# A change to a kernel

A Trainium2 kernel in raw Bass. Each change is traced through the code before it is run; then its result is given, and at the end why.

## The inputs

From the reference program:

~~~python
D_MODEL = 1024
BATCH = 1
SEQ = 512
DEPTH = 2
GRID_W = 64
N_MEM = 256
EPS = 1e-6
POOL_WIDTH = D_MODEL // 2
POOL_GROUPS = 4
POOL_GROUP_W = POOL_WIDTH // POOL_GROUPS
POOL_WINDOWS = (2, 4, 8, 16)
MLA_HEADS = 8
MLA_NOPE = 64
MLA_ROPE = 32
MLA_V = 64
MLA_QK = MLA_NOPE + MLA_ROPE
Q_LORA = D_MODEL // 4
KV_LORA = D_MODEL // 8
ROPE_THETA = 10000.0
Q_BLOCK = 128
W_IN_EVEN = POOL_WIDTH + Q_LORA + KV_LORA + MLA_ROPE
MIX_EVEN = POOL_WIDTH + MLA_HEADS * MLA_V
NA_HEADS = 16
NA_HEAD_DIM = 64
NA_KH = 8
NA_KW = 16
NA_WIDTH = NA_HEADS * NA_HEAD_DIM
MEM_HEADS = 4
MEM_HEAD_DIM = D_MODEL // MEM_HEADS
D_FF = 4 * D_MODEL
CTX_LEN = 256
N_RET_HEADS = 4
RET_HEAD_DIM = 128
N_GLA_HEADS = 4
GLA_KEY_DIM = 64
GLA_VAL_DIM = 128
GLA_GATE_RANK = 16
GLA_GATE_NORM = 16.0
D_FF_2 = 4 * D_MODEL
CHUNK = 64
ROPE_BASE = 10000.0
LN2 = 0.6931471805599453
RET_W = N_RET_HEADS * RET_HEAD_DIM
GLA_K = N_GLA_HEADS * GLA_KEY_DIM
GLA_V = N_GLA_HEADS * GLA_VAL_DIM
MIX_W = RET_W + GLA_V
def setup_inputs(seed=0):
    out = dict(first_inputs(seed))
    for name, value in second_inputs(seed + 1).items():
        if name != "x":
            out[name + "_2"] = value
    return out
def setup_inputs(seed=0):
    import zlib
    import numpy as np
    out = dict(_drawn_inputs(seed))
    spreads = {}
    factors = {'mix_norm_g': 4.163,
     'xattn_norm_g': 8.0,
     'mem_q_g': 8.0,
     'mem_tok_norm_g': 8.0,
     'mem_k_g': 8.0,
     'pool_scale': 4.696,
     'q_lora_g': 8.0,
     'kv_lora_g': 8.0,
     'mla_q_g': 8.0,
     'mla_k_g': 8.0,
     'na_q_g': 8.0,
     'na_k_g': 8.0,
     'na_rpb': 7.082,
     'ctx_2': 2.776,
     'norm1_g_2': 8.0,
     'gla_gate_b_2': 8.0,
     'gla_norm_g_2': 28.604,
     'norm2_g_2': 8.0,
     'final_g_2': 7.203}
    for name, (base, spread) in spreads.items():
        noise = np.random.default_rng([zlib.crc32(name.encode()), seed]).standard_normal(out[name].shape)
        drawn = base * np.exp(spread * noise) if base else spread * noise
        out[name] = jnp.asarray(drawn.astype(out[name].dtype))
    for name, factor in factors.items():
        out[name] = (out[name] * factor).astype(out[name].dtype)
    return out
~~~

## The kernel

This version passes the check below. Parts that the changes do not touch are left out, as marked.

~~~python
from contextlib import ExitStack
import concourse.bass as bass
import numpy as np
from concourse import mybir
F = mybir.dt.float32
R = mybir.dt.float32r
ALU = mybir.AluOpType
ACT = mybir.ActivationFunctionType
AX = mybir.AxisListType.X
EPS = 1e-6
S, C, D = 512, 256, 1024
NEG = -1.0e30
# ... lines 13 to 33 left out
        self.eng, self.ins = eng, ins
    def then_inc(self, *label):
        g = self.eng
        g.n += 1
        if self.ins is not None:
            self.ins.then_inc(g.sem, 1)
        g.name(label, g.sem, g.n)
class Transfer:
    def __init__(self, eng, ins):
        self.eng, self.ins = eng, ins
    def then_inc(self, sem, *label):
        g = self.eng
        g.sent[id(sem)] = g.sent.get(id(sem), 0) + 16
        if self.ins is not None:
            self.ins.then_inc(sem, 16)
        g.name(label, sem, g.sent[id(sem)])
class Engine:
    def __init__(self, e, sem, counts):
        self.e, self.sem, self.counts, self.n, self.seen, self.sent = e, sem, counts, 0, {}, {}
    def name(self, label, sem, value):
        if label:
            assert self.counts.get(label, (sem, value))[1] == value, label
            if self.e is None:
                assert label not in self.counts, label
                self.counts[label] = (sem, value)
    def wait_ge(self, *label):
        if label and self.e is None:
            return
        sem, value = self.counts[label] if label else (self.sem, self.n)
        if self.seen.get(id(sem), 0) < value:
            self.seen[id(sem)] = value
            if self.e is not None:
                self.e.wait_ge(sem, value)
    def matmul(self, o, l, r, start, stop):
        return Issued(self, self.e and self.e.matmul(o, l, r, start=start, stop=stop, skip_group_check=True))
    def transpose(self, o, i, ident):
        return Issued(self, self.e and self.e.transpose(o, i, ident))
    def activation(self, o, i, f, **kw):
        return Issued(self, self.e and self.e.activation(o, i, f, **kw))
# ... lines 73 to 75 left out
    def tensor_tensor(self, o, a, b, op):
        return Issued(self, self.e and self.e.tensor_tensor(o, a, b, op))
    def tensor_scalar(self, o, a, s1, s2, op0, op1=None):
        if op1 is None:
            return Issued(self, self.e and self.e.tensor_scalar(o, a, s1, None, op0))
        return Issued(self, self.e and self.e.tensor_scalar(o, a, s1, s2, op0, op1))
# ... lines 82 to 93 left out
    def dma_start(self, dst, src):
        return Transfer(self, self.e and self.e.dma_start(dst, src))
# ... lines 96 to 99 left out
        self.bank, self.ps, self.t0, self.n, self.opens = bank, ps, t0, n, opens
# ... lines 101 to 107 left out
        self.pairs, self.tiles = [], []
# ... lines 109 to 114 left out
def program(nc, A, out):
    ctx = ExitStack()
    def sem(name):
        return ctx.enter_context(nc.semaphore(name))
    s_pe, s_act, s_dve, s_sp, s_pool = sem("pe_done"), sem("act_done"), sem("dve_done"), sem("sp_done"), sem("pool_done")
# ... lines 120 to 125 stand in the diff
    s_bounce = sem("bounce_written")
    s_mla = sem("mla_tables_landed")
    s_rope, s_kr = sem("rope_landed"), sem("key_rope_landed")
    s_ctx = sem("ctx_landed")
    s_ret = [sem("ret_rope_landed0"), sem("ret_rope_landed1")]
    s_drel = [sem("ret_distance_landed0"), sem("ret_distance_landed1")]
    s_up = [sem("gate_up_landed0"), sem("gate_up_landed1")]
    s_out = sem("out_written")
    s_away, s_back = [sem("x_away0"), sem("x_away1")], [sem("x_back0"), sem("x_back1")]
    s_caway, s_cback = sem("ctx_away"), sem("ctx_back")
    s_gaway = [[sem(f"gates_away{l}{g}") for g in range(2)] for l in range(2)]
    s_gback = [[sem(f"ret_gate_back{l}{h}") for h in range(4)] for l in range(2)]
    s_mback = [sem("gla_gates_back0"), sem("gla_gates_back1")]
# ... lines 139 to 141 left out
    def place(shape, dt=F, offset=None):
        names[0] += 1
        n = int(np.prod(shape[1:])) * 4
        if offset is None:
            offset, at[0] = at[0], at[0] + (n + 31) // 32 * 32
        assert offset + n <= end, (shape, offset, n, end)
        return nc.alloc_sbuf_tensor_at(f"t{names[0]}", shape, dt, offset=offset)
    class Area:
        def __init__(self, base, top=end):
            self.at, self.top = base, top
        def __call__(self, shape, dt=F):
# ... lines 153 to 156 left out
    class AreaPair:
        def __init__(self, a, top, b):
            self.a, self.top, self.b = a, top, b
        def __call__(self, shape, dt=F):
# ... lines 161 to 163 left out
    X = place([128, 8, S])
    YB = at[0]
    Y = place([128, 4096])
# ... lines 167 to 170 left out
    STG = [place([128, 2048]) for _ in range(2)]
    HLbase = [at[0], at[0] + 16384]
    HL = [place([128, 2, 2048], R) for _ in range(2)]
    CST = place([128, CN])
    VEC = place([128, VN])
    MOD = [place([128, 48, 2]) for _ in range(2)]
    GM = place([128, 4, 8])
    SIL = place([128, 8, 2])
    LG = place([128, 48])
    SQ = [place([128, S]) for _ in range(2)]
    RS = [place([128, S]) for _ in range(2)]
# ... lines 182 to 188 stand in the diff
    D1 = DYN + 2 * 8 * (S + C) * 4
    D1S = DYN + 2 * 8 * S * 4
    P = [ctx.enter_context(nc.psum_tensor(f"ps{i}", [128, 512], F)) for i in range(8)]
    def cst(name, rows_=128, cols=None):
        o = COFF[name]
        w = dict(CSTS)[name] if cols is None else cols
        return CST[0:rows_, o:o + w]
    def vec(name, i=0, n=1, rows_=128):
        o = VOFF[name] + i
        return VEC[0:rows_, o:o + n]
# ... lines 199 to 263 left out
    U = Tiles()
    bl = cols(A["w_mem_kv"], range(0, 2048, 256))
    U.kvk = [feat(bl[b], two(b), ctx_only) for b in range(4)]
    U.kvv = [toks(bl[4 + b], [4, 5]) for b in range(4)]
    U.mix_out, U.mq, U.mo, U.ff = {}, {}, {}, {}
# ... lines 269 to 280 left out
        U.mix_out[l] = [feat(i, two(b), lat) for b, i in enumerate(cols(w, q4))]
        U.mq[l] = [feat(i, two(b), lat) for b, i in enumerate(cols(A["w_mem_q"][l], q4))]
        U.mo[l] = [feat(i, two(b), lat) for b, i in enumerate(cols(A["w_mem_o"][l], q4))]
        U.ff[l] = mlp(A["w_ff1"][l], A["w_ff2"][l], lat)
    U.rq, U.rk, U.rv, U.rg, U.gq, U.gk, U.kt, U.gv, U.gg, U.gd, U.out2r, U.out2, U.ff2 = ({} for _ in range(13))
# ... lines 286 to 288 left out
        U.rg[l] = [feat(bl[b], two(b), [s]) for s in segs for b in range(2)]
        U.gg[l] = [feat(bl[2 + b], two(b), segs) for b in range(2)]
        U.gd[l] = feat(bl[4], [0], both, [128])
        U.gk[l] = feat(bl[5], [0, 1], both)
        U.kt[l] = toks(bl[5], list(range(6)))
        U.gq[l] = feat(bl[6], [0, 1], segs)
        U.gv[l] = [toks(bl[7 + b], list(range(6))) for b in range(2)]
        U.rq[l] = [feat(bl[9 + b], two(b), segs) for b in range(2)]
        U.rk[l] = [feat(bl[11 + b], two(b), both) for b in range(2)]
        U.rv[l] = [toks(bl[13 + b], list(range(6))) for b in range(2)]
        setno[0] = 0
        w = A["w_out_2"][l]
        U.out2r[l] = [single(block(w, 0, 4, 512 * b, 512), list(range(4 * b, 4 * b + 4)), segs) for b in range(2)]
        U.out2[l] = [feat(block(w, 4, 4, 0, 512), [0, 1, 2, 3], segs)] + by_stream(block(w, 4, 4, 512, 512), [4, 5, 6, 7], segs)
        U.ff2[l] = mlp(A["w_mlp1_2"][l], A["w_mlp2_2"][l], segs)
    mod_steps = [s for s in range(32) if s % 4 != 1 or s < 5 or s > 21][:24]
# ... lines 305 to 316 left out
    ar = Area(D1)
# ... lines 318 to 322 left out
    ar = Area(D1S)
# ... lines 324 to 327 left out
    E0.R, E0.U, E0.U2 = [ar([128, S + 32]) for _ in range(4)], ar([128, S + 32]), ar([128, S + 32])
    E0.PW, E0.RQ, E0.RQS, E0.NRQ = ar([128, 4, 128]), ar([128, 64]), ar([128, 64]), ar([128, 64])
    ar = Area(pt, pt + 16384)
    E0.CQ, E0.CKV, E0.KR, E0.KSQ, E0.SN = ar([128, 2, S]), ar([128, S]), ar([128, S]), ar([128, S]), ar([128, S])
    E0.WKV = ar([128, 1024])
    ar = Area(HRbase := DYN, D1S)
    E0.QF, E0.KX = ar([128, 8, S]), ar([128, 8, S])
    spare = U.pool[1].i % 2
    E0.SB = [place([128, 4, S], F, HLbase[spare] + 8192 * i) for i in range(2)]
    E0.QROPE = place([128, 2, S], F, STGbase[spare])
    E0.KRR = RS[0]
    ar = Area(D1S)
    O1 = Tiles()
    O1.M = place([128, 2, 8, S], R, ar.at)
    O1.Q, O1.K, O1.V = ar([128, 8, S]), ar([128, 8, S]), ar([128, 4, D])
    O1.SB = [ar([128, 4, 256]) for _ in range(2)]
    O1.PT = [ar([128, 2, S]) for _ in range(2)]
    O1.BT = [ar([128, 272]) for _ in range(2)]
    O1.BE = [ar([128, 512]) for _ in range(2)]
    O1.MASK, O1.RCOL = ar([128, 512]), ar([128, 4])
    O1.EPQ, O1.EPR = (O1.SB[i][:, 0:2, :].rearrange("p a b -> p (a b)") for i in range(2))
    ar = Area(D1S)
    MA = Tiles()
    MA.Q, MA.M = place([128, 8, S], F, ar.at), ar([128, 2, 8, S], R)
    MA.SB = [ar([128, 4, 256]) for _ in range(2)]
    MA.PT = [ar([128, 2, S]) for _ in range(2)]
    def ff_area(T, with_ada):
        ar = Area(DYN + 2 * 8 * T * 4)
        f = Tiles()
        f.HID = [ar([128, 2, 4, T], R) for _ in range(2)]
# ... lines 358 to 366 stand in the diff
    T = S + C
    ar = Area(D1)
    H = Tiles()
    H.Q, H.K, gqk = ar([128, 4, T]), ar([128, 4, T]), ar.at
    H.GQ, H.GK, H.MG = ar([128, 2, T]), ar([128, 2, T]), place([128, 4, T], F, gqk)
    H.RG = [place([128, S], F, ar.at + 2048 * i) for i in range(3)]
    H.KT = ar([128, 6, 256])
    H.GV, H.DT, H.UP, H.DEC = ar([128, 6, 512]), ar([33, T]), ar([33, 512]), ar([128, 2, 12])
    ar = Area(HRbase, D1)
    H.G, H.QD, H.KI = ar([128, 6, 256]), ar([128, 2, T]), ar([128, 2, T])
    H.KE, H.STT, H.O = ar([128, 6, 256]), ar([128, 2, 12, 128]), ar([128, 4, T])
    ar = Area(XB, YB)
    H.V, H.GT = ar([128, 6, 512]), [ar([128, S]) for _ in range(2)]
    ar = Area(YB, YB + 8192)
    H.DR, H.SC = ar([128, XR]), ar([128, S])
    H.RH = place([128, 2, 4, T], R, D1)
    ar = Area(YB + 8192, YB + 16384)
    H.CT, H.GS = ar([128, XR]), [ar([128, 256]) for _ in range(2)]
    ar = Area(D1)
    XN = ar([128, 8, S])
    OT = [ar([128, D]) for _ in range(4)]
# ... lines 388 to 451 left out
    def mixed_units(l):
# ... lines 453 to 458 left out
        for x, u in enumerate(g):
            out_ += [("ret", v) for v in r[y:len(r) * (x + 1) // n]] + [("gla", u)]
            y = min(len(r), len(r) * (x + 1) // n)
            out_ += [("out", ("product" if v[0] == "p" else "add", int(v[1]))) for v in behind.get(u, "").split()]
        return out_
        return out_
# ... lines 465 to 470 stand in the diff
            for label in free[b]:
                pe.wait_ge(*label)
        def weights(u):
# ... lines 474 to 510 left out
        def square_sum(key, bank, n, ks, buf, count=8):
            for k in ks:
# ... lines 513 to 515 left out
                pe.matmul(P[bank][:, 0:n], cst("ones"), buf[k % 2][:, 0:n], k == 0, k == count - 1).then_inc(
                    "sumsq", key, k)
            free[bank] = [("rs", key)]
        def last_sums(key, segs):
            for s, n in segs:
# ... lines 521 to 523 left out
                for k in (6, 7):
                    pe.wait_ge("square", (key, s), k)
                    pe.matmul(P[6 + s][:, 0:n], cst("ones"), (SQ, SQC)[s][k % 2][:, 0:n], False, k == 7).then_inc("sumsq", (key, s), k)
# ... lines 527 to 546 left out
        def head_sum(key, bank, ones_, n, rows_, bufs):
            opening(bank)
            for j, b in enumerate(bufs):
                pe.wait_ge("hsq", key, j)
                pe.matmul(P[bank][0:rows_, 0:n], ones_, SQ[b][0:rows_, 0:n], j == 0, j == len(bufs) - 1).then_inc(
                    "hss", key, j)
            free[bank] = [("rs", key)]
        def attention(key, nh, nk, scores, sc_ready, sbanks, tbanks, vw, vm, dst, sb, pt, prep):
# ... lines 555 to 568 left out
            for h in range(-1, nh + 1):
                for q in range(4):
# ... lines 571 to 580 left out
                    if h > 0 and q < vm:
                        g, m = h - 1, q
                        bk = 4 + (g + m) % 2
                        r0, r1, _ = dst(g, m)
# ... lines 585 to 596 left out
        def project_out(us, x, ready_k, key=None, segs=()):
# ... lines 598 to 602 left out
                stream_by_stream(us[1:], x, ready_k, key, segs)
        def feed_forward(ff, tiles, x, ready_k, key, segs, l=None):
            f1, f2 = ff
            step = [0]
# ... lines 607 to 626 stand in the diff
                    if l is not None and u is f1[0][0]:
                        last_sums(f"ff{l}", [(0, S)])
                    modulate()
            up(0)
# ... lines 631 to 643 left out
        for k in range(8):
            bk = k % 4
            opening(bk)
            for i in range(2):
                ins = pe.transpose(P[bk][:, 128 * i:128 * i + 128], K0.MIN[i][:, 128 * k:128 * k + 128], cst("ident"))
            ins.then_inc("memT", k)
            free[bk] = [("memT_out", k)]
        square_sum(("mem", 0), 6, C, range(8), SQ)
# ... lines 652 to 675 left out
        pe.matmul(P[7][64:96, :], cst("perm96")[64:96, 64:96], E0.KR[64:96, :], True, True).then_inc("krot")
        free[7] = [("krt",)]
# ... lines 678 to 707 left out
        free[6] = [("rs", "mlar")]
# ... lines 709 to 861 left out
        square_sum(("n1_0", 1), 7, C, range(8), SQC)
        for l in range(2):
            hybrid_tensor(pe, l, feature, tokens, square_sum, opening, free, normed, project_out, feed_forward)
        for i in range(4):
            for part in range(2):
                bk = 2 * (i % 2) + part
                opening(bk)
                for k in range(4):
                    kk = 4 * part + k
                    pe.wait_ge("nlo", "fin", kk, 0)
                    ins = pe.transpose(P[bk][:, 128 * k:128 * k + 128], XN[:, kk, 128 * i:128 * i + 128], cst("ident"))
                ins.then_inc("outT", i, part)
                free[bk] = [("out_part", i, part)]
    def hybrid_tensor(pe, l, feature, tokens, square_sum, opening, free, normed, project_out, feed_forward):
        nkey, segs, tasks = f"n1_{l}", segs_of(l), ret_tasks(l)
        x = normed(nkey)
        def turn(m):
# ... lines 879 to 883 left out
            pe.wait_ge("ret_rope", l)
            pe.matmul(P[bk][:, :], cst("perm2d"), src, True, True).then_inc("rot", l, m)
            free[bk] = [("rotv", l, m)]
# ... lines 887 to 892 stand in the diff
        for u in U.gv[l]:
            tokens(u, HR2, x)
        for b, u in enumerate(U.rq[l] + U.rk[l]):
# ... lines 896 to 920 left out
        def values(y):
# ... lines 922 to 926 left out
            pe.matmul(P[ob][:, 0:n], H.V[:, i, 128 * h:128 * h + 128], SQ[y % 2][:, 0:n], first, last).then_inc("rpv", l, y)
            if last:
                free[ob] = [("fcopy", l, h, int(q0 > 0))]
        def ret(u):
# ... lines 931 to 936 left out
            elif u[0] == "mean":
# ... lines 938 to 941 left out
                pe.matmul(P[bk][:, 0:n], cst("ones"), TMP[z][:, 0:n], True, True).then_inc("fmean", l, h, z)
                free[bk] = [("fcentre", l, h, z)]
            elif u[0] == "var":
# ... lines 945 to 948 left out
                pe.matmul(P[bk][:, 0:n], cst("ones"), RS[z][:, 0:n], True, True).then_inc("sumsq", ("fin", l, h, z), 0)
# ... lines 950 to 1058 left out
    def scalar(act):
        done = [-1]
# ... lines 1061 to 1118 left out
        def early_root(key, s, n, bank=None):
# ... lines 1120 to 1123 left out
        def norm(key, streams, hr, hr_free, cols=None, only=(0, 1), middle={}):
# ... lines 1125 to 1158 left out
        def raise_tile(key, gain, k, after, cols=None):
            act.wait_ge(*after)
            if cols is None:
                act.activation(HR1[:, 0, k, :], X[:, k, :], ACT.Copy, scale=vec(gain, k)).then_inc("nhi", key, k, 0)
            else:
# ... lines 1164 to 1166 left out
                act.activation(v, X[:, k, :], ACT.Copy, scale=vec(gain, k)).then_inc("nv", key, k, 0)
                act.wait_ge("nv", key, k, 0)
                act.activation(blocked(HR1[:, 0, k, :]), cols(v), ACT.Copy).then_inc("nhi", key, k, 0)
        def attention(key, nh, nk, sbanks, tbanks, scale, biased, vm, dst, out_hr, sb, pt, prep):
            kts = nk // 128
            def copies(h, c):
                for x in range(c * kts, c * kts + kts):
                    kt, qt = x // 4, x % 4
                    if qt == 3:
# ... lines 1176 to 1178 left out
                        act.activation(pt[h % 2][:, kt, :], P[tbanks[(h * kts + kt) % len(tbanks)]][:, :], ACT.Copy).then_inc(
                            "pt", key, h, kt)
            for h in range(-1, nh + 1):
                for q in range(4):
# ... lines 1183 to 1196 left out
                    if h > 0 and q < vm:
# ... lines 1198 to 1200 left out
                        act.activation(out_hr[r0:r1, 0, k, 0:S], P[4 + (g + m) % 2][r0:r1, :], ACT.Copy).then_inc(
# ... lines 1202 to 1208 left out
        def project_out(us, key, streams, gain=None):
# ... lines 1210 to 1216 left out
                        square_of(key, v.s, dst, n, t.m, ("ev", u.n, t.m, z))
                        if v.s == 1 and t.m == 5:
                            early_root(key, 0, S)
# ... lines 1220 to 1225 stand in the diff
                if l is not None and s - 1 in mod_steps:
                    b = mod_steps.index(s - 1)
# ... lines 1228 to 1239 stand in the diff
                        act.wait_ge("ev", u.n, t.m, 0)
                        act.activation(TMP[x][:, :], TMP[x][:, :], ACT.Square).then_inc("sqr", key, j, t.m, 0)
                        if j >= 2:
                            act.wait_ge(*whole(f2[j - 2][1]))
                        act.wait_ge("sqr", key, j, t.m, 0)
                        act.activation(tiles.HID[j % 2][:, 0, t.m, :], TMP[x][:, :], ACT.Copy).then_inc("hidden_hi", key, j, t.m, 0)
            def up(j):
                if l is not None:
                    return up_late(j)
                for u in f1[j]:
                    start(u)
                    for t in u.tiles:
                        for z, v in enumerate(t.views):
# ... lines 1253 to 1265 left out
                            act.activation(hid, tb, ACT.Copy).then_inc("hidden_hi", key, j, t.m, v.s)
                            tmp_free[x] = ("hidden", key, j, t.m, v.s)
            tmp_free = {x: ("nlo", nkey, 7, len(streams) - 1) if l is None else None for x in range(2)}
            up(0)
            for j in range(8):
                if j < 7:
# ... lines 1272 to 1277 stand in the diff
                    if j == 7:
                        if l is not None:
                            rs_free[0] = ("ev", f1[7][1].n, 3, 0)
# ... lines 1281 to 1289 left out
        for k in range(0, 8, 2):
            act.wait_ge("memT", k)
            act.activation(K0.MT[:, k, :], P[k % 4][:, 0:C], ACT.Copy).then_inc("memT_out", k)
        act.wait_ge("eps")
        squares_of(("mem", 0), SQ, K0.MT, C, range(8), lambda k: ("memT_out", k))
# ... lines 1295 to 1301 stand in the diff
        act.wait_ge("lg_1m")
        act.activation(LG[:, 32:48], LG[:, 16:32], ACT.Ln).then_inc("lg_ln")
        for b, u in enumerate(U.kvk):
# ... lines 1305 to 1307 left out
            act.activation(X[:, k, :], P[6][:, :], ACT.Copy).then_inc("xT_out", k)
# ... lines 1309 to 1311 left out
        for b, u in enumerate(U.kvv):
            start(u)
            squares_of(("mix0", 0), SQ, X, S, two(b), lambda k: ("xT_out", k))
            if b == 0:
                head_root(("mk", 3), P[6][:, 0:C], 0, 1.0 / 256, 1, ("hn", ("mk", 3), 1))
            if b % 2:
                for t in u.tiles:
                    act.wait_ge(*ready(u, t))
                    act.activation(memV[:, t.m - 4, 256 * b:256 * b + 256], t.views[0].ps, ACT.Copy).then_inc("ev", u.n, t.m, 0)
# ... lines 1321 to 1325 left out
        act.activation(E0.KR[64:96, :], u.tiles[1].views[0].ps[96:128, :], ACT.Copy).then_inc("ev", u.n, 7, 0)
# ... lines 1327 to 1333 left out
        def pool_in(u):
            act.wait_ge("pads")
            for t in u.tiles:
                act.wait_ge(*ready(u, t))
                act.activation(E0.R[t.m][:, 16:16 + S], t.views[0].ps, ACT.Copy).then_inc("ev", u.n, t.m, 0)
# ... lines 1339 to 1341 left out
        for x, (kind, n) in enumerate(latent):
# ... lines 1343 to 1346 left out
            if kind == "k":
                for a in range(2):
                    act.activation(E0.KX[64 * a:64 * a + 64, 2 * n + a, :], ps[64 * a:64 * a + 64, :], ACT.Copy).then_inc("kx", n, a)
# ... lines 1350 to 1355 left out
        for i in (0, 2):
            act.wait_ge("val", i)
            act.activation(E0.V[:, i, :], P[latent_banks[i]][:, :], ACT.Copy).then_inc("val_out", i)
        def copies(h, kt):
# ... lines 1360 to 1362 left out
            act.activation(E0.PT[h % 2][:, kt, :], P[3 + kt % 2][:, :], ACT.Copy).then_inc("pt", h, kt)
# ... lines 1364 to 1473 left out
    def hybrid_scalar(act, l, start, square, sq_free, rs_free, roots, norm, project_out, feed_forward, early_root):
# ... lines 1475 to 1523 left out
        def ret(u):
# ... lines 1525 to 1551 left out
            elif u[0] == "half":
# ... lines 1553 to 1555 left out
                act.activation(H.RH[:, 0, h, t0:t0 + n], H.K[:, h, t0:t0 + n], ACT.Copy).then_inc("chi", l, h, z)
# ... lines 1557 to 1560 left out
        def gla(u):
# ... lines 1562 to 1586 left out
            elif u[0] == "sum":
                x = u[1]
                if x < len(sums):
# ... lines 1590 to 1595 left out
                    act.activation(SQ[x % 2][:, 0:n], H.O[:, h, t0:t0 + n], ACT.Square).then_inc("square", ("gla", l), x)
                if 0 < x <= len(sums):
# ... lines 1598 to 1601 left out
                    act.wait_ge("sumsq", ("gla", l), y)
# ... lines 1603 to 1606 left out
                    act.activation(SQ[y % 2][:, 0:n], g, ACT.Square, scale=1.0 / 16).then_inc("guess2", ("gla", l, y))
                if x >= 2:
                    gla_high(x - 2)
        def gla_high(x):
# ... lines 1611 to 1613 left out
            act.activation(HR2[:, 0, 4 + h, t0:t0 + n], H.MG[:, h, t0:t0 + n], ACT.Copy, scale=-1.0).then_inc("chi", l, 4 + h, z)
# ... lines 1615 to 1619 left out
        streams = [(X, S), (CX, C)][:len(segs)]
        project_out(U.out2[l], f"n2_{l}", streams)
        norm(f"n2_{l}", [(P[6 + s], n, (0, S)[s], lambda k, s=s: MOD[l][:, 24 + k, s:s + 1]) for s, (_, n) in enumerate(streams)],
             HR2, [whole(U.out2[l][-1])], middle={3: lambda: start(U.ff2[l][0][0][0])} | (
# ... lines 1624 to 1629 stand in the diff
            while done[0] < min(upto, len(blocks) - 1):
                done[0] += 1
                i = done[0]
                for h in range(2):
                    w = slice(1024 * h, 1024 * h + 1024)
                    dve.wait_ge("hi", i, h)
                    dve.tensor_tensor(HL[i % 2][:, 1, w], STG[i % 2][:, w], HL[i % 2][:, 0, w].bitcast(F),
                                      ALU.subtract).then_inc("lo", i, h)
        def start(u):
            convert(u.i + 1)
        def newton_begin(items, inv_n):
            for (key, ps, r) in items:
                dve.wait_ge("ln", key)
                dve.tensor_scalar(ps, ps, inv_n, EPS, ALU.mult, ALU.add).then_inc("mean", key)
        def newton_end(items):
            for (key, ps, r) in items:
# ... lines 1646 to 1651 left out
                dve.scalar_tensor_tensor(r, ps, 1.5, r, ALU.add, ALU.mult).then_inc("rs", key)
# ... lines 1653 to 1661 left out
        def norm(key, streams, hr, lo_free=(), cols=None, only=(0, 1), between=None):
            seq = [(k, s) for s in range(len(streams)) if s in only for k in range(8)]
            def low(x):
# ... lines 1665 to 1668 left out
                if cols is not None:
                    dve.tensor_tensor(blocked(lo), by_columns(v), blocked(hi.bitcast(F)), ALU.subtract).then_inc("nlo", key, k, s)
                elif sh is None:
                    dve.tensor_tensor(lo, v, hi.bitcast(F), ALU.subtract).then_inc("nlo", key, k, s)
                else:
                    dve.scalar_tensor_tensor(lo, v, sh(k), hi.bitcast(F), ALU.add, ALU.subtract).then_inc("nlo", key, k, s)
# ... lines 1675 to 1697 left out
        def scaled_begin(key, ps, inv_n, extra, last):
            dve.wait_ge("hss", key, last)
            dve.scalar_tensor_tensor(ps, ps, inv_n, extra, ALU.mult, ALU.add).then_inc("mean", key)
# ... lines 1701 to 1705 left out
        def lower_tile(key, gain, k, cols=None):
            o, h = HR1[:, 1, k, :], HR1[:, 0, k, :].bitcast(F)
            dve.wait_ge("nhi", key, k, 0)
            if cols is None:
                dve.scalar_tensor_tensor(o, X[:, k, :], vec(gain, k), h, ALU.mult, ALU.subtract).then_inc("nlo", key, k, 0)
            else:
                dve.tensor_tensor(blocked(o), cols(TMP[k % 2][:, :]), blocked(h), ALU.subtract).then_inc("nlo", key, k, 0)
        def attention(key, nh, nk, sbanks, scale, bias, vm, dst, out_hr, sb, prep, biased_by=None):
# ... lines 1714 to 1722 left out
            for h in range(-1, nh + 1):
                if h + 1 == nh:
                    divide(nh - 1, 3)
                for q in range(4):
                    if h + 1 < nh:
# ... lines 1728 to 1731 left out
                        if bias:
# ... lines 1733 to 1736 left out
                            dve.scalar_tensor_tensor(o.rearrange("p (a b) -> p a b", b=64), ps.rearrange("p (a b) -> p a b", b=64),
                                                     scale, biased_by(g, q), ALU.mult, ALU.add).then_inc("sfree", key, g, q)
# ... lines 1739 to 1747 left out
                    if h > 0 and q < vm:
# ... lines 1749 to 1751 left out
                        dve.tensor_tensor(out_hr[r0:r1, 1, k, 0:S], P[4 + (g + m) % 2][r0:r1, :],
                                          out_hr[r0:r1, 0, k, 0:S].bitcast(F), ALU.subtract).then_inc("ol", key, g, m)
                    prep(h, q)
                prep(h, 4)
        def add_to(u, streams, after=None, gain=None, tiles=None):
            for t in u.tiles if tiles is None else tiles:
                dve.wait_ge(*ready(u, t))
                for z, v in enumerate(t.views):
# ... lines 1760 to 1762 left out
                    if gain is None:
                        dve.tensor_tensor(dst, v.ps, dst, ALU.add).then_inc("ev", u.n, t.m, z)
                    else:
                        dve.scalar_tensor_tensor(dst, v.ps, gain(t.m, v.s), dst, ALU.mult, ALU.add).then_inc("ev", u.n, t.m, z)
# ... lines 1767 to 1776 left out
        def feed_forward(ff, tiles, key, streams, l=None, gain=None):
            f1, f2 = ff
            step = [0]
            at_t = [0]
            def sums_low():
# ... lines 1782 to 1803 stand in the diff
                    acc = tiles.ACC[s % 2]
                    dve.wait_ge("ada", l, s)
                    dve.wait_ge("sil")
                    for kk in range(8):
                        for c in range(2):
# ... lines 1809 to 1811 left out
                            else:
                                dve.wait_ge(*(("macc0", l, s, c) if kk == 1 else ("maccp", l, s, kk - 1, c)))
                                ins = dve.scalar_tensor_tensor(o, w, x, o, ALU.mult, ALU.add)
# ... lines 1815 to 1818 left out
            def up(j):
                for u in f1[j]:
                    start(u)
                    first = l is not None and u is f1[0][0]
                    if first:
                        modulate()
                        newton([((f"ff{l}", 0), P[6][:, :], RS[0][:, :])], 1.0 / D)
                    if l is not None:
                        for x, t in enumerate(u.tiles):
                            dve.wait_ge(*ready(u, t))
                            dve.wait_ge("rs", (f"ff{l}", 0))
# ... lines 1830 to 1838 left out
                    for t in u.tiles:
                        for z, v in enumerate(t.views):
# ... lines 1841 to 1844 left out
                            dve.tensor_tensor(hid[:, 1, t.m, v.t0:v.t0 + v.n], TMP[x][:, 0:v.n],
                                              hid[:, 0, t.m, v.t0:v.t0 + v.n].bitcast(F), ALU.subtract).then_inc(
# ... lines 1847 to 1988 left out
        project_out(U.mix_out[0], [(X, S)], key="xat0", norm_gain="xat_g0")
# ... lines 1990 to 2019 left out
        for b, u in enumerate(U.na_qk):
# ... lines 2021 to 2028 left out
            if b == 0:
# ... lines 2030 to 2043 left out
                dve.scalar_tensor_tensor(r, ps, 1.5, r, ALU.add, ALU.mult).then_inc()
# ... lines 2045 to 2068 left out
        for h in range(-1, 17):
            if h == 15:
                divide(15, 3)
            for q in range(4):
# ... lines 2073 to 2083 left out
                if h > 0 and q == 1:
# ... lines 2085 to 2087 left out
                    dve.tensor_tensor(by_columns(O1.M[r0:r0 + 64, 1, g // 2, :]), blocked(P[4 + g % 2][r0:r0 + 64, :]),
                                      by_columns(O1.M[r0:r0 + 64, 0, g // 2, :].bitcast(F)), ALU.subtract).then_inc("ol", "na", g)
        project_out(U.mix_out[1], [(X, S)], key="xat1", norm_gain="xat_g1")
        memory_attention(1)
        banks = [2, 5] + [t.views[0].bank for t in U.ff[1][1][7][1].pairs[0]]
# ... lines 2093 to 2096 left out
        early_newton("n1_0", 0, S)
# ... lines 2098 to 2102 left out
        for k in range(8):
            dve.scalar_tensor_tensor(XN[:, k, :], X[:, k, :], vec("fin_g", k), RS[0][:, :], ALU.mult, ALU.mult).then_inc(
                "nlo", "fin", k, 0)
        for i in range(4):
            dve.wait_ge("outT", i, 1)
            dve.tensor_copy(OT[i][:, 512:1024], P[2 * (i % 2) + 1][:, :]).then_inc("out_part", i, 1)
# ... lines 2109 to 2115 stand in the diff
                    "gm", l, which, c)
            dve.wait_ge("gm", l, which, 1)
        hr_free = [whole(U.ff[1][1][7][1]) if l == 0 else whole(U.ff2[0][1][7][-1])]
        modulation(0, f"n1_g{l}")
# ... lines 2120 to 2123 left out
        norm(nkey, [(P[6], S, 0, X, lambda k: GM[:, 0, k:k + 1], lambda k: MOD[l][:, k, 0:1]),
                    (P[7], C, S, CX, lambda k: GM[:, 1, k:k + 1], lambda k: MOD[l][:, k, 1:2])], HR2, hr_free, between=next_weights)
        def turned(m):
# ... lines 2127 to 2132 left out
            dve.tensor_tensor(x, x, v, ALU.add).then_inc("turned", l, m)
# ... lines 2134 to 2138 left out
                    dve.tensor_copy(dst[:, t.m, 256 * b:256 * b + 256], t.views[0].ps).then_inc("ev", u.n, t.m, 0)
        for u in U.rg[l] + U.gg[l]:
            start(u)
        dve.memset(H.DT[32:33, :], 1.0).then_inc("gate_ones", l)
# ... lines 2143 to 2148 stand in the diff
                dve.tensor_copy(H.GK[:, t.m, v.t0:v.t0 + v.n], v.ps).then_inc("ev", u.n, t.m, z)
        even_tokens(U.kt[l], H.KT, 0)
        start(U.gq[l])
        for b, u in enumerate(U.gv[l]):
# ... lines 2153 to 2176 left out
        def ret(u):
# ... lines 2178 to 2186 left out
            elif u[0] == "task" and u[1] < len(tasks):
# ... lines 2188 to 2192 left out
                if q0 == 0 and i >= 4:
# ... lines 2194 to 2196 left out
                    dve.tensor_tensor(a[:, 0:n], H.CT[:, x1:x1 + n], H.CT[:, x2:x2 + n], ALU.add).then_inc()
# ... lines 2198 to 2205 left out
            elif u[0] == "mean":
# ... lines 2207 to 2210 left out
                dve.scalar_tensor_tensor(v, P[ret_bank(l, u)][:, 0:n], -1.0 / 128, v, ALU.mult, ALU.add).then_inc("fcentre", l, h, z)
            elif u[0] == "end":
# ... lines 2213 to 2217 left out
                dve.scalar_tensor_tensor(y, P[ret_bank(l, ("var", h, z))][:, 0:n], 128 * EPS, y, ALU.add, ALU.mult).then_inc(
# ... lines 2219 to 2372 left out
    def gpsimd(pl):
# ... lines 2374 to 2392 left out
        for m in range(4):
            pl.wait_ge("ev", U.pool[m // 2].n, m, 0)
            a, b, c = E0.R[m], E0.U, E0.U2
            lo, hi, step = 8, 8 + S + 15, 1
# ... lines 2397 to 2441 left out
        for l in range(2):
# ... lines 2443 to 2481 left out
                pl.wait_ge("fdone", l, 3, len(segs) - 1)
                pl.dma_start(CX, A["c_away"].rearrange("p (k t) -> p k t", k=8)).then_inc(s_cback, "c_back", l)
            add_squares(f"n2_{l}", [n for _, n in segs])
# ... lines 2485 to 2498 stand in the diff
        sp.dma_start(K0.MIN[0][:, :], A["mem"][0, 0:128, :]).then_inc(s_first)
        sp.dma_start(K0.MIN[1][:, :], A["mem"][0, 128:256, :]).then_inc(s_first, "mem_in")
        sp.dma_start(VEC[:, :], A["vec"]).then_inc(s_vecs, "vec_in")
        stream(1)
        for i in range(4):
            sp.dma_start(K0.XIN[i][:, :], A["x"][0, 128 * i:128 * i + 128, :]).then_inc(s_x, "x_in", i)
        sp.wait_ge("zeros")
        b = A["bounce"]
        sp.dma_start(b[0:128].rearrange("(a n) -> a n", a=1), ZB[0:1, :]).then_inc(s_bounce)
        sp.dma_start(b[128 + RPB:256 + RPB].rearrange("(a n) -> a n", a=1), ZB[0:1, :]).then_inc(s_bounce)
        for h in range(0, 16, 4):
            sp.dma_start(b[128 + 29760 * h:128 + 29760 * (h + 4)].rearrange("(h c n) -> h c n", h=4, c=64),
                         bass.AP(A["na_rpb"].tensor, 465 * h, [[465, 4], [0, 64], [1, 465]])).then_inc(s_bounce, "bounce", h)
        before(U.kvv[3])
        sp.wait_ge(*whole(U.kvv[3]))
        sp.dma_start(E0.INV[:, :, :], A["poolinv"]).then_inc(s_mla)
        sp.dma_start(E0.PW[:, :, :], A["pool_w"][0].rearrange("g c d -> c g d")).then_inc(s_mla)
        sp.dma_start(E0.WQ[:, :, :], rows(A["w_uqx"])).then_inc(s_mla)
        sp.dma_start(E0.SN[64:96, :], A["sin32"]).then_inc(s_mla)
        sp.dma_start(E0.WKV[:, :], A["w_ukvx"]).then_inc(s_mla, "mla_weights")
        before(U.pool[1])
        sp.wait_ge("lo", U.pool[1].i, 1)
        sp.dma_start(E0.QROPE[:, :, :], A["qrope"]).then_inc(s_rope, "qrope")
        sp.wait_ge("krr")
        sp.wait_ge(*whole(U.pool[1]))
# ... lines 2524 to 2530 left out
        sp.wait_ge("qf", 7)
        before(U.ff[0][1][7][1])
        sp.wait_ge(*whole(U.ff[0][1][7][1]))
        sp.dma_start(O1.MASK[:, :], A["namask"]).then_inc(s_mask, "mask_in")
        sp.wait_ge("bounce", 12)
        for h in range(16):
            if h == 2:
                before(U.mix_out[1][0])
            if h >= 2:
                sp.wait_ge("bias", h - 2, 1)
# ... lines 2541 to 2548 left out
        for i in range(2):
            sp.dma_start(CIN[i][:, :], A["ctx_2"][0, 128 * i:128 * i + 128, :]).then_inc(s_ctx, "ctx_in", i)
        before(U.ff[1][1][7][1])
        sp.wait_ge(*whole(U.ff[1][1][7][1]))
        for l in range(2):
            if l == 1:
                before(U.ff2[0][1][7][-1])
                sp.wait_ge(*whole(U.ff2[0][1][7][-1]))
            sp.dma_start(H.CT[:, 0:S], A["cos2d"]).then_inc(s_ret[l])
            sp.dma_start(H.CT[:, S:2 * S], A["sin2d"]).then_inc(s_ret[l], "ret_rope", l)
            sp.dma_start(H.UP[:, :], A[f"up{l}"]).then_inc(s_up[l], "gate_up", l)
            before(U.gk[l])
            sp.wait_ge(*(("c_away", l) if l == 0 else ("nv", f"n1_{l}", 7, 1)))
            sp.dma_start(H.DR[:, :], A["drel"]).then_inc(s_drel[l], "ret_distance", l)
        stream(len(blocks))
        for i in range(4):
            for part in range(2):
                sp.wait_ge("out_part", i, part)
            sp.dma_start(out[0, 128 * i:128 * i + 128, :], OT[i][:, :]).then_inc(s_out, "stored", i)
        sp.wait_ge("stored", 3)
# ... lines 2569 to 2571 left out
    with nc.Block() as blk:
        @blk.sync
        def _(e):
            sync(Engine(e, s_sp, counts))
        @blk.tensor
        def _(e):
            tensor(Engine(e, s_pe, counts))
        @blk.scalar
        def _(e):
            scalar(Engine(e, s_act, counts))
        @blk.vector
        def _(e):
            vector(Engine(e, s_dve, counts))
        @blk.gpsimd
        def _(e):
# ... lines 2587 to 2621 left out
    cl, key = (i // 64 * 8 + i % 8)[:, None], np.arange(256) // 64 * 8 + np.arange(256) % 8
# ... lines 2623 to 2633 left out
    ar = (row[None, :] * fr[:, None]).astype(f4).astype(np.float64)
# ... lines 2635 to 2647 left out
def lay_out(inputs):
# ... lines 2649 to 2659 left out
    g, gk, one = a["mla_q_g"][0], a["mla_k_g"][0], np.ones(64, np.float32)
# ... lines 2661 to 2669 left out
    arrays["vec"] = np.ascontiguousarray(np.concatenate([v[n] for n, _ in VECS], 1))
# ... lines 2671 to 2683 left out
        arrays[n] = np.ascontiguousarray(x)
    return arrays
def build(nc, arrays):
# ... lines 2687 to 2692 stand in the diff
def kernel(**inputs):
    import concourse.bacc as bacc
    from concourse.bass_utils import run_bass_kernel_spmd
# ... lines 2696 to 2700 left out
~~~

## The check

Each version is built for the chip and then run in the instruction-level simulator with its race detector on. The run must end, and the outputs must be finite and agree with the reference within bounds. A version can fail by a data race, a semaphore race, a deadlock, NaN or inf, wrong values, a read of memory that it has not written, or a refusal by the build. The simulator fills memory that was never written with NaN and refuses most reads of bytes that still belong to an earlier tile. The race detector takes semaphore waits and drains, with what follows from them, as order. Queue order serves between TensorE's matmuls and transposes, except in the row-tile case below; on another engine it does not order a compute instruction's write after an earlier compute instruction's read, whatever the distance. It also counts as data races, when nothing orders them, two engines on one PSUM bank and 32-partition quadrant, reads included; two matmuls from different row tiles of one tiling mode into one bank and quadrant; and two Pool instructions in which different Q7 cores both read or both write the same 16 partitions, the cores being counted from each operand's start partition. A wait on an engine's compute instruction covers its earlier compute instructions. Most reads of SBUF or PSUM bytes last written under another tensor's name are refused, padding included.

## Change 1, to the kernel above

~~~diff
--- before.py
+++ after.py
@@ -120,6 +120,7 @@
     s_stage = [sem("weights_landed0"), sem("weights_landed1")]
     s_ada = [sem("ada_landed0"), sem("ada_landed1")]
     s_bias = [sem("bias_landed0"), sem("bias_landed1")]
+    s_row, s_mod = [sem("mod_row_away0"), sem("mod_row_away1")], sem("mod_landed")
     s_mask = sem("mask_landed")
     s_first = sem("consts_mem_landed")
     s_vecs, s_x = sem("vectors_landed"), sem("x_landed")
@@ -182,7 +183,6 @@
     TMP = [place([128, S]) for _ in range(2)]
     ST4 = [place([128, 4]) for _ in range(8)]
     EP = place([128, 1])
-    ONES = place([128, 2], R)
     DYN = at[0]
     HR2 = place([128, 2, 8, S + C], R, DYN)
     HR1 = place([128, 2, 8, S], R, DYN)
@@ -358,9 +358,11 @@
         if with_ada:
             f.ADA = [ar([128, 2048]) for _ in range(2)]
             f.ACC = [ar([128, 2, 256]) for _ in range(2)]
-            f.ACH = [ar([128, 2, 2, 256], R) for _ in range(2)]
+            f.ACH = [ar([128, 2, 512], R) for _ in range(2)]
+            f.ROW = [ar([1, 512]) for _ in range(2)]
         return f
     FF1, FF2 = ff_area(S, True), ff_area(S + C, False)
+    FF1.ONES = place([128, 128], R, D1 + 57344)
     SQC = [place([128, C], F, D1 + b) for b in (57344, 60544)]
     ar = Area(D1)
     CIN = [place([128, D], F, D1 + 49152 + 4096 * i) for i in range(2)]
@@ -465,6 +467,11 @@
     latent = [x for j in range(4) for x in (("k", j), ("q", 2 * j), ("q", 2 * j + 1))]
     latent_banks = (2, 5, 0, 1, 3, 4)
     squares = (SQ[0], SQ[1], TMP[0], TMP[1])
+    def mod_turn(pe, l, bk):
+        pe.wait_ge("mod_in", l)
+        for y in range(4):
+            ins = pe.transpose(P[bk][:, 24 * y:24 * y + 24], SQ[1][0:24, 128 * y:128 * y + 128], cst("ident")[0:24, 0:24])
+        ins.then_inc("modT", l)
     def tensor(pe):
         free = {b: [] for b in range(8)}
         def opening(b):
@@ -607,20 +614,20 @@
             def modulate():
                 s = step[0]
                 step[0] += 1
+                if l == 1 and s == 5:
+                    opening(6)
+                    mod_turn(pe, 0, 6)
+                    free[6] = [("mod", 0, 3)]
                 if l is None or s - 2 not in mod_steps:
                     return
                 b = mod_steps.index(s - 2)
+                opening(7)
+                pe.wait_ge("ones_r", l)
+                pe.wait_ge("mhi", l, b)
+                pe.matmul(P[7][:, :], tiles.ONES[:, :], tiles.ACH[b % 2][:, 0, :], True, False)
                 pe.wait_ge("mlo", l, b)
-                pe.wait_ge("ones_r")
-                opening(7)
-                for m in range(2):
-                    for c in range(2):
-                        y = 4 * m + 2 * c
-                        for half in range(2):
-                            ins = pe.matmul(P[7][:, y:y + 2], tiles.ACH[b % 2][:, half, c, 128 * m:128 * m + 128], ONES[:, :],
-                                            half == 0, half == 1)
-                ins.then_inc("mps", l, b)
-                free[7] = [("mod", l, b)]
+                pe.matmul(P[7][:, :], tiles.ONES[:, :], tiles.ACH[b % 2][:, 1, :], False, True).then_inc("mps", l, b)
+                free[7] = [("mrow", l, b)]
             def up(j):
                 for u in f1[j]:
                     feature(u, x, ready_k)
@@ -887,6 +894,10 @@
         for u in U.rg[l] + U.gg[l]:
             feature(u, HR2, x)
         feature(U.gd[l], HR2, x)
+        if l == 0:
+            opening(7)
+            mod_turn(pe, 1, 7)
+            free[7] = [("mod", 1, 3)]
         feature(U.gk[l], HR2, x)
         tokens(U.kt[l], HR2, x)
         feature(U.gq[l], HR2, x)
@@ -1220,6 +1231,16 @@
         def feed_forward(ff, tiles, nkey, key, segs, streams, l=None):
             f1, f2 = ff
             at_t, step = [0], [0]
+            if l is not None:
+                act.activation(tiles.ONES[:, :], cst("ones"), ACT.Copy).then_inc("ones_r", l)
+            def sums_row():
+                s = step[0]
+                if l is not None and s - 3 in mod_steps:
+                    b = mod_steps.index(s - 3)
+                    act.wait_ge("mps", l, b)
+                    if b >= 2:
+                        act.wait_ge("row_away", l, b - 2)
+                    act.activation(tiles.ROW[b % 2][:, :], P[7][0:1, :], ACT.Copy).then_inc("mrow", l, b)
             def sums_high():
                 s = step[0]
                 step[0] += 1
@@ -1228,12 +1249,14 @@
                     act.wait_ge("macc", l, b, 1)
                     if b >= 2:
                         act.wait_ge("mps", l, b - 2)
-                    act.activation(tiles.ACH[b % 2][:, 0, :, :], tiles.ACC[b % 2][:, :, :], ACT.Copy).then_inc("mhi", l, b)
+                    act.activation(tiles.ACH[b % 2][:, 0, :], tiles.ACC[b % 2][:, :, :].rearrange("p c n -> p (c n)"),
+                                   ACT.Copy).then_inc("mhi", l, b)
             def up_late(j):
                 for u in f1[j]:
                     start(u)
                     if u is f1[0][0]:
                         roots([((nkey, 0), P[6][:, :], 128, 0, ("sumsq", (nkey, 0), 7))], 1.0 / D)
+                    sums_row()
                     convert(u.i + 2)
                     sums_high()
                     for x, t in enumerate(u.tiles):
@@ -1272,6 +1295,7 @@
                     up(j + 1)
                 for b, u in enumerate(f2[j]):
                     start(u)
+                    sums_row()
                     if l is not None and j < 7:
                         convert(u.i + 2)
                     sums_high()
@@ -1295,7 +1319,6 @@
         convert(0)
         act.wait_ge("vec_in")
         norm("mem", [(P[6], C, S, None)], HR2, [])
-        act.activation(ONES[:, :], cst("ones", 128, 2), ACT.Copy).then_inc("ones_r")
         act.activation(SIL[:, :, :], vec("cvec", 0, 16).rearrange("p (k c) -> p k c", c=2), ACT.Silu).then_inc("sil")
         act.exp_ln_tables()
         act.activation(LG[:, 0:16], vec("decay", 0, 16), ACT.Exp).then_inc("lg_exp")
@@ -1624,6 +1647,12 @@
                  {5: lambda: early_root(f"n2_{l}", 1, C)} if l == 0 else {}))
         feed_forward(U.ff2[l], FF2, f"n2_{l}", "n1_1" if l == 0 else "fin", [n for _, n in segs], streams)
     RANGES = ((640, 1152), (256, 640), (1152, 1408), (0, 256))
+    def mod_columns(dve, l, bk):
+        dve.wait_ge("modT", l)
+        for y in range(4):
+            c, m = y // 2, y % 2
+            dve.tensor_tensor(MOD[l][:, m::2, c], P[bk][:, 24 * y:24 * y + 24], vec(f"ada_b{l}", 0, 48)[:, m::2], ALU.add).then_inc(
+                "mod", l, y)
     def vector(dve):
         done = [-1]
         def convert(upto):
@@ -1782,22 +1811,13 @@
                 if l is not None and step[0] - 1 in mod_steps:
                     b = mod_steps.index(step[0] - 1)
                     dve.wait_ge("mhi", l, b)
-                    dve.tensor_tensor(tiles.ACH[b % 2][:, 1, :, :], tiles.ACC[b % 2][:, :, :],
-                                      tiles.ACH[b % 2][:, 0, :, :].bitcast(F), ALU.subtract).then_inc("mlo", l, b)
+                    dve.tensor_tensor(tiles.ACH[b % 2][:, 1, :], tiles.ACC[b % 2][:, :, :].rearrange("p c n -> p (c n)"),
+                                      tiles.ACH[b % 2][:, 0, :].bitcast(F), ALU.subtract).then_inc("mlo", l, b)
             def modulate():
                 s = step[0]
                 step[0] += 1
-                if l is not None and s - 2 in mod_steps:
-                    b = mod_steps.index(s - 2)
-                    dve.wait_ge("mps", l, b)
-                    for m in range(2):
-                        k = 2 * b + m
-                        ps = P[7][:, 4 * m:4 * m + 4].rearrange("p (c a) -> p c a", a=2)[:, :, 0]
-                        ins = dve.tensor_scalar(MOD[l][:, k, :], ps, vec(f"ada_b{l}", k), None, ALU.add)
-                        if m == 0:
-                            ins.then_inc()
-                        else:
-                            ins.then_inc("mod", l, b)
+                if l == 1 and s == 6:
+                    mod_columns(dve, 0, 6)
                 if l is not None and s in mod_steps:
                     s = mod_steps.index(s)
                     wv = tiles.ADA[s % 2][:, :].rearrange("p (k n) -> p k n", k=8)
@@ -2109,7 +2129,7 @@
     def hybrid_vector(dve, l, start, newton, norm, add_to, project_out, feed_forward):
         nkey, segs, tasks = f"n1_{l}", segs_of(l), ret_tasks(l)
         def modulation(which, name):
-            dve.wait_ge("mod", l, 23)
+            dve.wait_ge("mod", l, 3)
             o = 24 * which
             for c in range(2):
                 dve.scalar_tensor_tensor(GM[:, c, :], MOD[l][:, o + 8:o + 16, c], 1.0, vec(name, 0, 8), ALU.add, ALU.mult).then_inc(
@@ -2143,6 +2163,8 @@
         start(U.gd[l])
         u = U.gk[l]
         start(u)
+        if l == 0:
+            mod_columns(dve, 1, 7)
         for t in u.tiles:
             dve.wait_ge(*ready(u, t))
             for z, v in enumerate(t.views):
@@ -2485,14 +2507,28 @@
             add_squares("n1_1" if l == 0 else "fin", [n for _, n in segs])
     def sync(sp):
         done = [-1]
+        rows_at = {U.ff[l][0][0][0].i + s + 6: (l, b) for l in range(2) for b, s in enumerate(mod_steps)}
+        rows_back = {U.ff[1][0][0][0].i + 4: (0, ("ff1", 0)), U.gg[0][1].i: (1, ("n1_0", 0))}
+        def row_out(l, b):
+            sp.wait_ge("mrow", l, b)
+            sp.dma_start(A["mod_rows"][l, b:b + 1, :], FF1.ROW[b % 2][:, :]).then_inc(s_row[b % 2], "row_away", l, b)
+        def row_in(l, key):
+            sp.wait_ge("row_away", l, 22)
+            sp.wait_ge("row_away", l, 23)
+            sp.wait_ge("sumsq", key, 7)
+            sp.dma_start(SQ[1][0:24, :], A["mod_rows"][l]).then_inc(s_mod, "mod_in", l)
         def stream(upto):
             while done[0] < min(upto, len(blocks) - 1):
+                if done[0] in rows_back:
+                    row_in(*rows_back[done[0]])
                 done[0] += 1
                 i = done[0]
                 src, kc, n = blocks[i]
                 if i >= 2:
                     sp.wait_ge("lo", i - 2, 1)
                 sp.dma_start(STG[i % 2][:, 0:kc * n].rearrange("p (k n) -> p k n", k=kc), src).then_inc(s_stage[i % 2], "landed", i)
+                if done[0] in rows_at:
+                    row_out(*rows_at[done[0]])
         def before(u):
             stream(u.i + 1)
         sp.dma_start(CST[:, :], A["cst"]).then_inc(s_first)
@@ -2687,6 +2723,7 @@
     A = {n: nc.dram_tensor(f"in_{n}", x.shape, F, kind="ExternalInput").ap() for n, x in arrays.items()}
     for name, n in (("x_away", 4096), ("c_away", 2048), ("gates_away", 6144)):
         A[name] = nc.dram_tensor(name, (128, n), F).ap()
+    A["mod_rows"] = nc.dram_tensor("mod_rows", (2, 24, 512), F).ap()
     A["bounce"] = nc.dram_tensor("bounce", (16 * 64 * 465 + 256,), F).ap()
     out = nc.dram_tensor("out_0", (1, S, D), F, kind="ExternalOutput").ap()
     program(nc, A, out)
~~~

### Trace

**Step 1, the diff in order.**
- Semaphores: `s_row` (two) and `s_mod` (one) are added.
- `ONES [128,2]` is dropped.
- `FF1.ACH` is reshaped to [128,2,512]. `FF1.ROW`, two [1,512] tiles, is added. `FF1.ONES [128,128]` is placed at D1+57344.
- `mod_turn`: four transposes of `SQ[1][0:24]` into a bank.
- TensorE `modulate`: two 512-wide matmuls into bank 7, freed by `mrow`. A turn into bank 6 is added at l=1, s=5.
- TensorE hybrid: a turn into bank 7 before `gk`, l=0.
- ScalarE: the `ONES` copy, `sums_row` (bank 7 row 0 into `ROW`), the new `ACH` view, calls in both loops, and the old `ONES` copy removed.
- VectorE: `mod_columns`, the `mlo` view, the per-step `MOD` write replaced, and `modulation` waits `("mod", l, 3)`.
- SP: `rows_at`, `rows_back`, `row_out` and `row_in` inside `stream`.
- DRAM: `mod_rows` (2,24,512).

**Step 2, step numbers.** `mod_steps` keeps s%4 != 1 or s<5 or s>21, cut to 24: 0-4, 6-8, 10-12, 14-16, 18-20 (17 entries), then 22-28. The last three, b=21, 22, 23, are s=26, 27, 28. With 16 f1 and 16 f2 units there are 32 steps, 0 to 31. `mps` runs at step s+2 and `mrow` at s+3. The last are 30 and 31, so every trip occurs.

**Step 3, values.** Does the row layout match the old one? `ACH` flattens c then n, so column 256c+128m+p holds channel block k=2b+m. `mod_turn` cuts 128y, and `c, m = y // 2, y % 2` gives y=2c+m. The 24 rows are b, and `MOD[l][:, m::2, c]` takes k=2b+m with the same stride on the bias. The all-ones stationary operand sums over the partitions into every output row, and row 0 is kept. First matmul True/False, second False/True: one group over one 2 KiB bank. The layout agrees.

**Step 4, operands.** `ACH` and `ONES` are both R, N=512 fp32, one full bank. Each transpose has a 24-partition input, a 24x24 identity and a [128,24] fp32 output. `mod_columns` has a single PSUM input. ScalarE reads P[7] row 0. All are legal by the Trainium skill's page on PSUM.

**Step 5, bank 7.** Does TensorE overwrite bank 7 before the row is copied? `opening(7)` waits `mrow(b-1)`. With adjacent s, that is ScalarE step s_b+2, the step of `mps(b)`. `sums_row` precedes ScalarE's waits on that step's tiles, so TensorE's wait is met without needing `mps(b)`. There is no cycle. ScalarE reads after `("mps", l, b)`, so no bank conflict either.

**Step 6, SP blocking.** `row_out(l,b)` waits `mrow` after issuing block ff.i+s+6. ScalarE's step s+3 needs, in `start`, block s+4, already issued. Taking block order as step order, nothing closes a cycle. `row_in(0)` stands before block ff1.i+5 and needs `sumsq ff1 7` from step 0. TensorE turns after the step 5 tiles, and VectorE reads at step 6. No hang appears here.

**Step 7, bytes of the new tiles**, measured from D1S. `HID` 0..32768, `ADA` ..49152, `ACC` ..53248, `ACH` ..61440, `ROW[0]` 61440..63488, `ROW[1]` 63488..65536. `CIN[0]` starts at D1+49152, which is D1S+65536, so the rows end exactly there. `ONES` starts at D1S+73728, where `CIN[1]` ends, and shares bytes with `SQC[0]`, and with `O1.MASK` (D1S+71808..73856) and `RCOL`. `MASK` is loaded after `sp.wait_ge(*whole(U.ff[0][1][7][1]))`, which follows the last `mps` of layer 0 on TensorE. `ONES` is rewritten for layer 1 before use under its own name. The writers of `SQC` and some earlier readers are in lines left out, so that part stays unjudged.

**Step 8, who else holds the bytes of `ROW`?** `O1` starts at D1S too: `Q`, `K`, `V` are 3 x 16384 = 49152; `SB` two of 4096 to 57344; `PT[0]` 57344..61440; `PT[1]` 61440..65536. `PT[1]` is therefore exactly `ROW[0]` and `ROW[1]`, partition 0 included. Attention of layer 1 writes `PT[1]` for its odd heads. What orders that write after the DMA reads of layer 0's rows?

**Step 9, the last rows of layer 0.** b=21 leaves with block ff.i+32, b=22 with +33, b=23 with +34. `before(U.ff[0][1][7][1])` streams only up to +32. Rows 22 and 23 leave in the later `stream` at `if h == 2: before(U.mix_out[1][0])`. The increments are on `s_row[0]` and `s_row[1]`. The waits on `row_away` are:
- ScalarE, `act.wait_ge("row_away", l, b - 2)`, which within layer 0 reaches b-2=21 at most;
- SP, `row_in`, for 22 and 23, at `U.ff[1][0][0][0].i + 4`, in layer 1's feed-forward, long after attention;
- ScalarE in layer 1's feed-forward, later still.

The label is new, so unprinted unchanged lines cannot wait for it.

**Step 10, can another wait stand in?** Weight blocks +35 and on are issued after the row DMA on SP, and ScalarE waits for their `landed`. That shows the row DMA was issued, not that it finished reading. The Trainium skill's page on DMA says completion is not FIFO per issuing engine and that the full semaphore increment is the ordering a kernel has. The later block's semaphore is `s_stage`, not `s_row`. So the reads of `ROW[0]` (b=22) and `ROW[1]` (b=23) have no order before the attention write of `PT[1]`. In time they are some ten blocks apart, so the values would probably be right, but the detector works from waits.

**Step 11, the same place in layer 1.** Rows 22 and 23 of layer 1 share bytes with `H.GV` (D1+43008..55296; rows at D1+45056). There `row_in(1)` waits both rows, `mod_in` gates the TensorE turn, and VectorE's `modT` wait comes before `gk` and hence before `gv`. That closes layer 1 for VectorE. Layer 0 has no counterpart before attention.

**Step 12, `SQ[1]` as landing place.** `row_in` waits `sumsq` 7, the last read of the old squares, and both final rows, so every DRAM row has landed. Later writers of `SQ[1]` follow the turn by a long chain, partly in unseen lines.

**Step 13, weighing.** The arithmetic, the operands and the SP/ScalarE/TensorE cycle appear sound. What remains is the write of `O1.PT[1]` against the outgoing DMAs of layer 0's rows 22 and 23, missing an order on every schedule. The forecast is a data race. The reservation is a detector that credits DMA queue order.

Verdict before the run: it fails with a data race (chance of passing: 21 in 100).

### Result

The version passed the check.

## Why change 1 passed

A near version failed with a semaphore race:

~~~text
SemaphoreRace: SP (I-488) waits for semaphore $111 mod_row_away0 >= 192, which can be met by SP (I-381) (incremented it to 192) and also by SP (I-485) (incremented it to 208): on hardware the wait may pass after either.
~~~

From that version to this one:

~~~diff
--- before.py
+++ after.py
@@ -2509,5 +2509,5 @@
         done = [-1]
         rows_at = {U.ff[l][0][0][0].i + s + 6: (l, b) for l in range(2) for b, s in enumerate(mod_steps)}
-        rows_back = {U.ff[1][0][0][0].i + 6: (0, ("ff1", 0)), U.gg[0][1].i: (1, ("n1_0", 0))}
+        rows_back = {U.ff[1][0][0][0].i + 4: (0, ("ff1", 0)), U.gg[0][1].i: (1, ("n1_0", 0))}
         def row_out(l, b):
             sp.wait_ge("mrow", l, b)
~~~

The rule comes from the message: a wait is racy if different increments, with no order between them, can meet it. `s_row[b % 2]` is shared by both layers and never cleared. Each parity gets 12 rows of 16 per layer, so layer 0's row 22 brings `mod_row_away0` to 192 and layer 1's row 0 to 208.

`row_in(0)` waits for 192. The near version keyed it to `U.ff[1][0][0][0].i + 6`. `rows_at` uses that same index for layer 1's row 0, since its `s` is 0. In `stream`, `row_out` runs after the block and `rows_back` is tested on the next pass. So SP issued the DMA that reaches 208 before the wait for 192, and no printed wait ordered its increment after the one that reaches 192: I-381, I-485 and I-488 in the message.

With `+ 4`, `row_in` precedes block `+ 5`, while the first layer 1 row leaves after block `+ 6`. No 208 increment has been issued when either final row is awaited.

The other waits hold too. ScalarE's `act.wait_ge("row_away", l, b - 2)` precedes its `mrow` for b, and `row_out` waits on that `mrow` before the next increment of that parity. The early read does not hang: `sumsq` 7 belongs to the first unit.

The trace in hindsight. Steps 9 to 11 became the forecast. The overlap is counted correctly: `O1.PT[1]` covers both `ROW` tiles, and no printed wait on `row_away` for layer 0's rows 22 and 23 stands before layer 1's attention. The detector nevertheless accepted it. Likely it credits the completion of later SP transfers such as the weight blocks; no message shows this. Step 10 is false: it read the DMA page of the Trainium skill too broadly. That page denies order from a later transfer that runs on fewer SDMA engines, but it also says that within one queue of one engine a completed later descriptor means an earlier one has finished reading. The row transfers only read `ROW`, so a later weight block from SP that runs on all 16 engines, once its full count is awaited, would cover those reads. The shapes of the block sources are in lines left out, and the order was not run on a chip.

The place no step visited is the count on `s_row`. Step 6 tested `row_in` only for a hang, and step 12 took both final waits as proof of landing. Setting `rows_back` key `+ 4` beside `rows_at` key `+ 6`, with 192 and 208, would have shown the real risk and its closure.

To carry over. When a DMA semaphore carries counts across two layers, check that the next layer's first increment of that semaphore is ordered after every wait on an earlier layer's total, or after the increments that the wait counted.
